# A change to a kernel

A Trainium2 kernel in Tile. Each change is traced through the code before it is run; then its result is given, and at the end why.

## The reference

~~~python
import math
import jax
import jax.numpy as jnp
from jax import lax
import numpy as np
D_MODEL = 1024
BATCH = 1
SEQ = 256
DEPTH = 4
CHUNK = 64
N_MIXERS = 3
N_A = (DEPTH + 2) // 3
N_B = (DEPTH + 1) // 3
N_C = DEPTH // 3
D_FF = 2816
EPS = 1e-6
NEG_INF = -1e30
HEADS_A = 16
HEAD_DIM_A = D_MODEL // HEADS_A
LEFT_CHUNKS = 8
BAND = (LEFT_CHUNKS + 1) * CHUNK
REL_CLIP = 128
GMLP_CHUNK = 128
D_GATE = D_MODEL
GMLP_GROUPS = 8
GMLP_GROUP_DIM = D_GATE // GMLP_GROUPS
HEADS_C = 8
HEAD_DIM_C = D_MODEL // (2 * HEADS_C)
Q_BLOCK = 128
kernel_name = 'hybrid_streaming_interleaved_block'
def rms_norm(x, g):
    xf = x.astype(jnp.float32)
    y = xf * lax.rsqrt(jnp.mean(xf * xf, axis=-1, keepdims=True) + EPS)
    return (y * g.astype(jnp.float32)).astype(x.dtype)
def swiglu(h, w_in, w_out):
    gate, up = jnp.split(h @ w_in, 2, axis=-1)
    return (jax.nn.silu(gate) * up) @ w_out
def mixer_a(h, w_qkv, rel_bias, w_o):
    B, S, D = h.shape
    nc = S // CHUNK
    pad = LEFT_CHUNKS * CHUNK
    q, k, v = jnp.split(h @ w_qkv, 3, axis=-1)
    q = q.reshape(B, nc, CHUNK, HEADS_A, HEAD_DIM_A).transpose(1, 0, 2, 3, 4)
    k = jnp.pad(k.reshape(B, S, HEADS_A, HEAD_DIM_A), ((0, 0), (pad, 0), (0, 0), (0, 0)))
    v = jnp.pad(v.reshape(B, S, HEADS_A, HEAD_DIM_A), ((0, 0), (pad, 0), (0, 0), (0, 0)))
    rel = jnp.clip(pad + jnp.arange(CHUNK)[:, None] - jnp.arange(BAND)[None, :], -REL_CLIP, REL_CLIP) + REL_CLIP
    bias = rel_bias.astype(jnp.float32)[:, rel]
    scale = HEAD_DIM_A ** -0.5
    def one_chunk(args):
        c, qc = args
        start = c * CHUNK
        kb = lax.dynamic_slice_in_dim(k, start, BAND, axis=1)
        vb = lax.dynamic_slice_in_dim(v, start, BAND, axis=1)
        s = jnp.einsum('bqhd,bkhd->bhqk', qc, kb).astype(jnp.float32) * scale + bias
        valid = (start - pad + jnp.arange(BAND)) >= 0
        s = jnp.where(valid, s, NEG_INF)
        p = jax.nn.softmax(s, axis=-1).astype(vb.dtype)
        return jnp.einsum('bhqk,bkhd->bqhd', p, vb)
    o = lax.map(one_chunk, (jnp.arange(nc), q))
    o = o.transpose(1, 0, 2, 3, 4).reshape(B, S, D)
    return o @ w_o
def mixer_b(h, w_in, ln_g, ln_b, w_s, b_s, w_o):
    B, S, _ = h.shape
    n = S // GMLP_CHUNK
    u, v = jnp.split(jax.nn.gelu(h @ w_in, approximate=False), 2, axis=-1)
    vf = v.astype(jnp.float32)
    mu = jnp.mean(vf, axis=-1, keepdims=True)
    var = jnp.mean(jnp.square(vf - mu), axis=-1, keepdims=True)
    v = ((vf - mu) * lax.rsqrt(var + EPS) * ln_g.astype(jnp.float32) + ln_b.astype(jnp.float32)).astype(h.dtype)
    v = v.reshape(B, n, GMLP_CHUNK, GMLP_GROUPS, GMLP_GROUP_DIM)
    causal = jnp.tril(jnp.ones((GMLP_CHUNK, GMLP_CHUNK), dtype=bool))
    w = jnp.where(causal[None], w_s, 0.0)
    sv = jnp.einsum('gts,bnsgc->bntgc', w, v) + b_s.T[None, None, :, :, None]
    y = u * sv.reshape(B, S, D_GATE)
    return y @ w_o
def mixer_c(h, w_qkv, lam, subln_g, w_o, lambda_init):
    B, S, D = h.shape
    nb = S // Q_BLOCK
    q, k, v = jnp.split(h @ w_qkv, 3, axis=-1)
    q = q.reshape(B, nb, Q_BLOCK, HEADS_C, 2, HEAD_DIM_C).transpose(1, 0, 2, 3, 4, 5)
    k = k.reshape(B, S, HEADS_C, 2, HEAD_DIM_C)
    v = v.reshape(B, S, HEADS_C, 2 * HEAD_DIM_C)
    lamf = lam.astype(jnp.float32)
    lam_full = jnp.exp(jnp.sum(lamf[0] * lamf[1])) - jnp.exp(jnp.sum(lamf[2] * lamf[3])) + lambda_init
    slopes = 2.0 ** (-8.0 * (jnp.arange(HEADS_C, dtype=jnp.float32) + 1.0) / HEADS_C)
    kpos = jnp.arange(S)
    scale = HEAD_DIM_C ** -0.5
    def one_block(args):
        blk, qblk = args
        qpos = blk * Q_BLOCK + jnp.arange(Q_BLOCK)
        dist = jnp.abs(qpos[:, None] - kpos[None, :]).astype(jnp.float32)
        alibi = -slopes[:, None, None] * dist
        allowed = kpos[None, :] < (qpos[:, None] // CHUNK + 1) * CHUNK
        s = jnp.einsum('bqhmd,bkhmd->bmhqk', qblk, k).astype(jnp.float32) * scale + alibi
        s = jnp.where(allowed, s, NEG_INF)
        p = jax.nn.softmax(s, axis=-1)
        a = p[:, 0] - lam_full * p[:, 1]
        return jnp.einsum('bhqk,bkhe->bqhe', a.astype(v.dtype), v)
    o = lax.map(one_block, (jnp.arange(nb), q))
    o = o.transpose(1, 0, 2, 3, 4).reshape(B, S, HEADS_C, 2 * HEAD_DIM_C)
    o = rms_norm(o, subln_g) * (1.0 - lambda_init)
    return o.reshape(B, S, D) @ w_o
def setup_inputs(seed: int = 0) -> dict:
    key = jax.random.key(seed)
    ks = jax.random.split(key, 20)
    def nrm(k, shape, scale):
        return jax.random.normal(k, shape, jnp.float32) * scale
    D = D_MODEL
    return {
        'x': nrm(ks[0], (BATCH, SEQ, D), 1.0),
        'norm_g': 1.0 + nrm(ks[1], (DEPTH, 6, D), 0.05),
        'ff1_w_in': nrm(ks[2], (DEPTH, D, 2 * D_FF), D ** -0.5),
        'ff1_w_out': nrm(ks[3], (DEPTH, D_FF, D), D_FF ** -0.5),
        'ff2_w_in': nrm(ks[4], (DEPTH, D, 2 * D_FF), D ** -0.5),
        'ff2_w_out': nrm(ks[5], (DEPTH, D_FF, D), D_FF ** -0.5),
        'a_w_qkv': nrm(ks[6], (N_A, D, 3 * D), D ** -0.5),
        'a_rel_bias': nrm(ks[7], (N_A, HEADS_A, 2 * REL_CLIP + 1), 0.5),
        'a_w_o': nrm(ks[8], (N_A, D, D), D ** -0.5),
        'b_w_in': nrm(ks[9], (N_B, D, 2 * D_GATE), D ** -0.5),
        'b_ln_g': 1.0 + nrm(ks[10], (N_B, D_GATE), 0.05),
        'b_ln_b': nrm(ks[11], (N_B, D_GATE), 0.05),
        'b_w_s': nrm(ks[12], (N_B, GMLP_GROUPS, GMLP_CHUNK, GMLP_CHUNK), GMLP_CHUNK ** -0.5),
        'b_b_s': 1.0 + nrm(ks[13], (N_B, GMLP_GROUPS, GMLP_CHUNK), 0.1),
        'b_w_o': nrm(ks[14], (N_B, D_GATE, D), D_GATE ** -0.5),
        'c_w_qkv': nrm(ks[15], (N_C, D, 3 * D), D ** -0.5),
        'c_lambda': nrm(ks[16], (N_C, 4, HEAD_DIM_C), 0.1),
        'c_subln_g': 1.0 + nrm(ks[17], (N_C, 2 * HEAD_DIM_C), 0.05),
        'c_w_o': nrm(ks[18], (N_C, D, D), D ** -0.5),
    }
def reference(x, norm_g, ff1_w_in, ff1_w_out, ff2_w_in, ff2_w_out, a_w_qkv, a_rel_bias, a_w_o, b_w_in, b_ln_g, b_ln_b, b_w_s, b_b_s, b_w_o, c_w_qkv, c_lambda, c_subln_g, c_w_o):
    for i in range(DEPTH):
        g = norm_g[i]
        x = x + 0.5 * rms_norm(swiglu(rms_norm(x, g[0]), ff1_w_in[i], ff1_w_out[i]), g[1])
        h = rms_norm(x, g[2])
        kind, j = i % N_MIXERS, i // N_MIXERS
        if kind == 0:
            m = mixer_a(h, a_w_qkv[j], a_rel_bias[j], a_w_o[j])
        elif kind == 1:
            m = mixer_b(h, b_w_in[j], b_ln_g[j], b_ln_b[j], b_w_s[j], b_b_s[j], b_w_o[j])
        else:
            lambda_init = 0.8 - 0.6 * math.exp(-0.3 * i)
            m = mixer_c(h, c_w_qkv[j], c_lambda[j], c_subln_g[j], c_w_o[j], lambda_init)
        x = x + rms_norm(m, g[3])
        x = x + 0.5 * rms_norm(swiglu(rms_norm(x, g[4]), ff2_w_in[i], ff2_w_out[i]), g[5])
    return x
_drawn_inputs = setup_inputs
def setup_inputs(seed=0):
    import zlib
    import numpy as np
    out = dict(_drawn_inputs(seed))
    spreads = {}
    factors = {'b_ln_g': 3.789, 'b_ln_b': 3.65}
    for name, (base, spread) in spreads.items():
        noise = np.random.default_rng([zlib.crc32(name.encode()), seed]).standard_normal(out[name].shape)
        drawn = base * np.exp(spread * noise) if base else spread * noise
        out[name] = jnp.asarray(drawn.astype(out[name].dtype))
    for name, factor in factors.items():
        out[name] = (out[name] * factor).astype(out[name].dtype)
    return out
~~~

## The kernel

This version passes the check below.

~~~python
import math
from contextlib import ExitStack
import concourse.bass as bass
import concourse.tile as tile
from concourse import mybir
from concourse._compat import with_exitstack
from concourse.masks import make_identity
F32 = mybir.dt.float32
BF16 = mybir.dt.bfloat16
F32R = mybir.dt.float32r
AF = mybir.ActivationFunctionType
ALU = mybir.AluOpType
AX = mybir.AxisListType
P = 128
D = 1024
S = 256
DEPTH = 4
KD = D // P
DFF = 2816
NJ = DFF // P
EPS = 1e-6
CHUNK = 64
HA = 16
HC = 8
LAMBDA_LAYER = 2
LAMBDA_INIT = 0.8 - 0.6 * math.exp(-0.3 * LAMBDA_LAYER)
WC = 2048
PIECE = 1024
SLOTS = 8
MASKED = -1e30
FAR = 1e32
@with_exitstack
def encoder_trunk_kernel(
    ctx: ExitStack,
    tc: tile.TileContext,
    x_t: bass.AP,
    gains: bass.AP,
    w: bass.AP,
    a_bias: bass.AP,
    b_ln_g: bass.AP,
    b_ln_b: bass.AP,
    b_ws: bass.AP,
    b_bs: bass.AP,
    c_lambda: bass.AP,
    c_subln: bass.AP,
    out: bass.AP,
):
    nc = tc.nc
    const = ctx.enter_context(tc.tile_pool(name="const", bufs=1))
    wpool = ctx.enter_context(tc.tile_pool(name="wpool", bufs=3))
    act = ctx.enter_context(tc.tile_pool(name="act", bufs=1))
    tmp = ctx.enter_context(tc.tile_pool(name="tmp", bufs=2))
    small = ctx.enter_context(tc.tile_pool(name="small", bufs=2))
    pp = ctx.enter_context(tc.tile_pool(name="pp", bufs=3, space=bass.MemoryType.PSUM))
    pst = ctx.enter_context(tc.tile_pool(name="pst", bufs=2, space=bass.MemoryType.PSUM))
    ctx.enter_context(
        tc.manual_schedule(engines={mybir.EngineType.PE, mybir.EngineType.DVE, mybir.EngineType.Activation})
    )
    class Stream:
        def __init__(self):
            self.pieces = {}
            self.raws = []
            self.now = 0
            self.split_next = 0
            self.allowed = SLOTS
            self.held = True
            self.pending = None
        def load(self):
            c = len(self.raws)
            raw = wpool.tile([P, WC], F32, tag="raw", name="w_raw")
            self.raws.append(raw)
            if c > 0:
                nc.sync.dma_start(raw, w[c])
        def split(self):
            i = self.split_next
            self.split_next += 1
            while len(self.raws) <= i // 2:
                self.load()
            raw = self.raws[i // 2][:, (i % 2) * PIECE:(i % 2 + 1) * PIECE]
            hi = wpool.tile([P, PIECE], F32R, tag="hi", name="w_hi", bufs=SLOTS)
            lo = wpool.tile([P, PIECE], F32R, tag="lo", name="w_lo", bufs=SLOTS)
            if i == 0:
                for a in range(0, PIECE, PIECE // 2):
                    self.high(raw, hi, slice(a, a + PIECE // 2))
                    self.low(raw, hi, lo, slice(a, a + PIECE // 2))
            else:
                self.high(raw, hi, slice(0, PIECE))
                self.settle()
                self.pending = (raw, hi, lo, slice(0, PIECE))
            if i % 2 == 1:
                self.raws[i // 2] = None
            self.pieces[i] = (hi, lo)
        def high(self, raw, hi, cols):
            nc.scalar.copy(hi[:, cols], raw[:, cols])
        def low(self, raw, hi, lo, cols):
            nc.vector.tensor_tensor(lo[:, cols], raw[:, cols], hi[:, cols].bitcast(F32), op=ALU.subtract)
        def settle(self):
            if self.pending:
                self.low(*self.pending)
                self.pending = None
        def pump(self, most=None):
            while not self.held and self.split_next < min(self.allowed, 2 * w.shape[0]) and most != 0:
                self.split()
                most = most and most - 1
        def peek(self, ahead=0):
            if self.now + ahead == self.split_next - 1:
                self.settle()
            return self.pieces[self.now + ahead]
        def done(self, n=1, most=None):
            for _ in range(n):
                del self.pieces[self.now]
                self.now += 1
                self.allowed += 1
            self.pump(most)
        def hold(self):
            self.held = True
        def resume(self):
            self.held = False
            self.pump()
    W = Stream()
    def mm3(o, ah, al, bh, bl, start, stop, skip=False):
        nc.tensor.matmul(o, ah, bh, start=start, stop=False, skip_group_check=skip)
        nc.tensor.matmul(o, al, bh, start=False, stop=False, skip_group_check=skip)
        nc.tensor.matmul(o, ah, bl, start=False, stop=stop, skip_group_check=skip)
    def pair():
        return pp.tile([P, 2, 512], F32, tag="pp", name="pp_t")
    def bank():
        return pst.tile([P, 512], F32, tag="pst", name="pst_t")
    xr = act.tile([P, KD, S], F32, tag="xr", name="xr")
    g_sb = const.tile([P, DEPTH, 6, KD], F32, name="g_sb")
    nc.scalar.dma_start(g_sb, gains)
    W.load()
    def load_x(a, b):
        nc.sync.dma_start(xr[:, a:b, :], x_t[:, a:b, :])
    def load_first(a, b):
        nc.sync.dma_start(W.raws[0][:, a:b], w[0][:, a:b])
    load_x(0, 2)
    load_first(0, PIECE // 2)
    load_first(PIECE // 2, PIECE)
    load_x(2, 5)
    load_x(5, KD)
    load_first(PIECE, WC)
    W.load()
    nc.scalar.preload_act_table(AF.Sqrt)
    ident = const.tile([P, P], F32, name="ident")
    make_identity(nc, ident)
    ones = const.tile([P, 2], F32, name="ones")
    nc.vector.memset(ones, 1.0)
    eps_t = const.tile([P, 1], F32, name="eps_t")
    nc.vector.memset(eps_t, EPS)
    filler = const.tile([P, S], BF16, name="filler")
    nc.vector.memset(filler, 1.0)
    for i in (1, 5):
        nc.vector.tensor_scalar_mul(g_sb[:, :, i, :], g_sb[:, :, i, :], 0.5)
    class Warm:
        def __init__(self):
            self.ps = pair()
        def __call__(self, n):
            for _ in range(n):
                nc.tensor.matmul(self.ps[:, 0, 0:S], filler[:, 0:P], filler, start=True, stop=True)
    def column_sums(ps, sq, first, last):
        for h in range(2):
            nc.tensor.matmul(
                ps[:, h:h + 1], sq[:, h * P:(h + 1) * P], ones[:, 0:1],
                start=(first and h == 0), stop=(last and h == 1), skip_group_check=True,
            )
    def inv_sqrt(srcs, n, scale):
        sd = small.tile([P, n], F32, tag=f"sd{n}", name="sd")
        for cols, src, bias in srcs:
            nc.scalar.activation(sd[:, cols], src, AF.Sqrt, bias=bias, scale=scale)
        r = small.tile([P, n], F32, tag=f"rs{n}", name="rs")
        nc.vector.reciprocal(r, sd)
        return r
    def spread(col, ps):
        nc.tensor.matmul(ps, col.broadcast_to([P, P]), ident, start=True, stop=True)
    def spread2(r):
        ps = bank()
        for h in range(2):
            spread(r[:, h:h + 1], ps[:, h * P:(h + 1) * P])
        return ps[:, 0:S]
    class Normed:
        def __init__(self, update, gain):
            self.h = act.tile([P, KD, S], F32R, tag="xh", name="xh")
            self.l = act.tile([P, KD, S], F32R, tag="xl", name="xl")
            acc = tmp.tile([P, 2, S], F32, tag="sqacc", name="sqacc", bufs=1)
            self.acc = acc
            groups = ((0, 1), (1, 2), (2, 4), (4, 6), (6, 8))
            update.multiply(*groups[0])
            for g, (a, b) in enumerate(groups):
                update.add(a, b)
                for k in range(a, b):
                    nc.scalar.activation(self.h[:, k, :], xr[:, k, :], AF.Copy, scale=gain[:, k:k + 1])
                if g > 1:
                    self.square(a - 2)
                if g > 0:
                    self.low(gain, *groups[g - 1])
                if g + 1 < len(groups):
                    update.multiply(*groups[g + 1])
            self.square(KD - 2)
            self.low(gain, *groups[-1])
            nc.vector.tensor_tensor(self.acc, self.acc, self.sq, op=ALU.add)
            nc.vector.tensor_tensor(self.acc[:, 0, :], self.acc[:, 0, :], self.acc[:, 1, :], op=ALU.add)
            W.resume()
        def square(self, a):
            if a == 0:
                nc.scalar.activation(self.acc, xr[:, 0:2, :], AF.Square)
                return
            if a > 2:
                nc.vector.tensor_tensor(self.acc, self.acc, self.sq, op=ALU.add)
            self.sq = tmp.tile([P, 2, S], F32, tag="sq2", name="sq2")
            nc.scalar.activation(self.sq, xr[:, a:a + 2, :], AF.Square)
        def low(self, gain, a, b):
            for k in range(a, b):
                nc.vector.scalar_tensor_tensor(
                    self.l[:, k, :], xr[:, k, :], gain[:, k:k + 1], self.h[:, k, :].bitcast(F32),
                    op0=ALU.mult, op1=ALU.subtract,
                )
        def sums(self, func, keep):
            ps = bank()
            column_sums(ps, self.acc[:, 0, :], True, True)
            if keep:
                self.bias = small.tile([P, 2], F32, tag="epsv", name="epsv", bufs=2)
                nc.vector.tensor_scalar(self.bias, ps[:, 0:2], EPS / D, EPS * EPS, op0=ALU.mult, op1=ALU.add)
            self.tok = inv_sqrt([(slice(0, 2), ps[:, 0:2], eps_t)], 2, 1.0 / D)
            nc.scalar.preload_act_table(func)
        def spread(self):
            ps = spread2(self.tok)
            self.bc = tmp.tile([P, S], F32, tag="rbc", name="rbc", bufs=1)
            nc.scalar.copy(self.bc, ps)
    class Branch:
        def __init__(self, gain):
            self.gain = gain
        def tile_done(self, d, ps):
            if d == 0:
                self.yg = act.tile([P, KD, S], F32, tag="yg", name="yg")
                self.acc = tmp.tile([P, S], F32, tag="ysq", name="ysq", bufs=1)
            sq = tmp.tile([P, S], F32, tag="sq1", name="sq1") if d > 0 else self.acc
            nc.scalar.activation(sq, ps, AF.Square)
            nc.scalar.activation(self.yg[:, d, :], ps, AF.Copy, scale=self.gain[:, d:d + 1])
            if d == KD - 1:
                self.ss = bank()
                column_sums(self.ss, self.acc, True, False)
                self.warm = Warm()
                self.warm(1)
                column_sums(self.ss, sq, False, True)
            elif d > 0:
                nc.vector.tensor_tensor(self.acc, self.acc, sq, op=ALU.add)
        def finish(self, pre=None):
            if pre is None:
                srcs = [(slice(0, 2), self.ss[:, 0:2], eps_t)]
            else:
                srcs = [(slice(h, h + 1), self.ss[:, h:h + 1], pre[:, h:h + 1]) for h in range(2)]
            f = inv_sqrt(srcs, 2, 1.0 / D)
            self.warm(8)
            fb = spread2(f)
            self.warm(12)
            return Update(self.yg, fb)
    class Update:
        def __init__(self, yg, fb):
            self.yg, self.fb, self.t = yg, fb, {}
        def multiply(self, a, b):
            t = tmp.tile([P, 2, S], F32, tag="upd", name="upd")[:, 0:b - a, :]
            nc.vector.tensor_tensor(
                t, self.yg[:, a:b, :], self.fb.unsqueeze(1).broadcast_to([P, b - a, S]), op=ALU.mult
            )
            self.t[a] = t
        def add(self, a, b):
            nc.vector.tensor_tensor(xr[:, a:b, :], xr[:, a:b, :], self.t.pop(a), op=ALU.add)
    LARGE = {"h0": 4 * D, "h1": 2 * D, "l0": 2 * D, "l1": 4 * D}
    def large(tag, shape, dtype=F32):
        t = act.tile([P, LARGE[tag]], dtype, tag=tag, name=tag)
        n = math.prod(shape)
        return t[:, 0:n].rearrange("p (a b) -> p a b", a=shape[0]) if len(shape) > 1 else t[:, 0:n]
    def blocks(piece):
        return [part.rearrange("p (k c) -> p k c", k=KD) for part in piece]
    def project_pair(n, together, between=lambda piece: None, finish=lambda ps: None):
        ps = pair()
        if together:
            ws = [blocks(W.peek(i)) for i in range(4)]
            for k in range(KD):
                for xs in (n.h, n.l):
                    for i in range(4):
                        o = ps[:, i // 2, i % 2 * S:(i % 2 + 1) * S]
                        for part in ws[i] if xs is n.h else ws[i][:1]:
                            nc.tensor.matmul(
                                o, part[:, k, :], xs[:, k, :], start=(k == 0 and i % 2 == 0 and xs is n.h and part is ws[i][0]),
                                stop=(k == KD - 1 and xs is n.l), skip_group_check=True,
                            )
            W.done(4, 2)
        else:
            for i in range(4):
                wh, wl = blocks(W.peek())
                for k in range(KD):
                    mm3(
                        ps[:, i // 2, i % 2 * S:(i % 2 + 1) * S], wh[:, k, :], wl[:, k, :], n.h[:, k, :], n.l[:, k, :],
                        start=(k == 0), stop=(k == KD - 1),
                    )
                between(i)
                if i == 3:
                    finish(ps)
                W.done(1, 2)
        return ps
    def ffn(l, which, update):
        n = Normed(update, g_sb[:, l, 4 * which, :])
        hs = [large(tag, (n, S), F32R) for tag, n in (("h0", 16), ("h1", 6), ("l0", 8), ("l1", 14))]
        def hidden(k, n=1):
            h, l = (hs[0], k) if k < 16 else (hs[1], k - 16), (hs[2], k) if k < 8 else (hs[3], k - 8)
            return [t[:, a:a + n, :] for t, a in (h, l)]
        first = l == 0 and which == 0
        def gate(jp, ps):
            gs = tmp.tile([P, 2, S], F32, tag="gs", name="gs")
            nc.vector.tensor_tensor(gs, ps[:, :, 0:S], n.bc.unsqueeze(1).broadcast_to([P, 2, S]), op=ALU.mult)
            nc.scalar.activation(gs, gs, AF.Silu)
            hf = tmp.tile([P, 2, S], F32, tag="hf", name="hf", bufs=3)
            nc.vector.tensor_tensor(hf, ps[:, :, S:2 * S], gs, op=ALU.mult)
            hh, hl = hidden(2 * jp, 2)
            nc.scalar.copy(hh, hf)
            nc.vector.tensor_tensor(hl, hf, hh.bitcast(F32), op=ALU.subtract)
        held = [None]
        def between(jp):
            def at(i):
                if jp == 1 and i == 0:
                    n.sums(AF.Silu, keep=True)
                if jp == 1 and i == 1:
                    n.spread()
                    gate(0, held[0])
            return at
        for jp in range(NJ // 2):
            ps = project_pair(n, jp == 0 and not first, between(jp))
            if jp == 0:
                held[0] = ps
            else:
                gate(jp, ps)
        nc.scalar.preload_act_table(AF.Sqrt)
        br = Branch(g_sb[:, l, 4 * which + 1, :])
        b = 0
        for d in range(KD):
            o = pair()[:, 0, 0:S]
            for k in range(NJ):
                wh, wl = blocks(W.peek())
                hh, hl = hidden(k)
                mm3(o, wh[:, b, :], wl[:, b, :], hh[:, 0, :], hl[:, 0, :], start=(k == 0), stop=(k == NJ - 1))
                b += 1
                if b == KD:
                    if d == KD - 1 and k == NJ - 1:
                        W.hold()
                    W.done()
                    b = 0
            br.tile_done(d, o)
        return br.finish(n.bias)
    def project_out(parts, gain, between=lambda k: None):
        br = Branch(gain)
        ws = [blocks(W.peek(e)) for e in range(4)]
        os = [ps[:, e, 0:S] for ps in (pair(), pair()) for e in range(2)]
        for k in range(KD):
            between(k)
            oh, ol = parts(k)
            for (wh, wl), o in zip(ws, os):
                nc.tensor.matmul(o, wh[:, k, :], oh, start=(k == 0), stop=False, skip_group_check=True)
                nc.tensor.matmul(o, wl[:, k, :], oh, start=False, stop=False, skip_group_check=True)
            for (wh, wl), o in zip(ws, os):
                nc.tensor.matmul(o, wh[:, k, :], ol, start=False, stop=(k == KD - 1), skip_group_check=True)
            if k >= 4:
                W.pump(1)
        W.done(4, 2)
        for d in range(4):
            br.tile_done(d, os[d])
        for d in range(4, KD):
            o = pair()[:, 0, 0:S]
            wh, wl = blocks(W.peek())
            for k in range(KD):
                oh, ol = parts(k)
                mm3(o, wh[:, k, :], wl[:, k, :], oh, ol, start=(k == 0), stop=(k == KD - 1))
            if d == KD - 1:
                W.hold()
            br.tile_done(d, o)
            W.done(1, 2 if d < KD - 2 else 0)
        return br.finish()
    def joined(early, outs):
        def parts(k, n=None):
            return [x[:, k % 4] if n is None else x[:, k % 4:k % 4 + n] for x in (early if k < 4 else outs)]
        return parts
    class Wide:
        def __init__(self, n, done):
            self.n, self.done = n, done
        def block(self, piece, kk):
            wh, wl = [part.rearrange("p (k c) -> p k c", k=2)[:, kk % 2, :] for part in piece]
            for xs, ws, first in ((self.n.h, wh, True), (self.n.h, wl, False), (self.n.l, wh, False)):
                for t in range(2):
                    nc.tensor.matmul(
                        self.ps[:, t, :], xs[:, kk, t * P:(t + 1) * P], ws,
                        start=(kk == 0 and first), stop=(kk == KD - 1 and xs is self.n.l), skip_group_check=True,
                    )
        def run(self, between=lambda q: None, most=2):
            self.ps = pair()
            for q in range(4):
                for kk in (2 * q, 2 * q + 1):
                    self.block(W.peek(), kk)
                if q == 3:
                    self.done()
                between(q)
                W.done(1, most)
    BLOCKS = ((0, 0), (1, 1), (1, 0))
    def scale_qk(n, ps):
        qk = tmp.tile([P, 4, S], F32, tag="qk", name="qk")
        nc.vector.tensor_tensor(
            qk, ps.rearrange("p e (u t) -> p (e u) t", u=2), n.bc.unsqueeze(1).broadcast_to([P, 4, S]), op=ALU.mult
        )
        return qk
    def scores(q, k):
        sc = pair()
        for n, (qt, kt) in enumerate(BLOCKS):
            for m in range(2):
                rows = slice(m * 64, (m + 1) * 64)
                nc.tensor.matmul(
                    sc[:, m, n * P:(n + 1) * P], q[rows, qt * P:(qt + 1) * P], k[rows, kt * P:(kt + 1) * P],
                    start=True, stop=True,
                )
        return sc
    def soft_exp(s, scale):
        nm = small.tile([P, 2, 2], F32, tag="nm", name="nm")
        nc.vector.tensor_reduce(nm[:, :, 0], s[:, :, 0:P], axis=AX.X, op=ALU.max, negate=True)
        nc.vector.tensor_reduce(nm[:, :, 1], s[:, :, P:3 * P], axis=AX.X, op=ALU.max, negate=True)
        if scale != 1.0:
            nc.vector.tensor_scalar_mul(nm, nm, scale)
        sums = small.tile([P, 2, 2], F32, tag="sums", name="sums")
        e = tmp.tile([P, 2, 3 * P], F32, tag="hf", name="ex", bufs=3)
        for m in range(2):
            for qt, cols in ((0, slice(0, P)), (1, slice(P, 3 * P))):
                nc.scalar.activation(
                    e[:, m, cols], s[:, m, cols], AF.Exp, bias=nm[:, m, qt:qt + 1], scale=scale,
                    accum_out=sums[:, m, qt:qt + 1],
                )
        return e, sums
    def inverse(sums):
        r = small.tile([P, 2, 2], F32, tag="rsum", name="rsum")
        nc.vector.reciprocal(r, sums)
        return r
    def transpose_probs(p, dst):
        ps = bank()
        for blk, at in ((0, 0), (2, 1), (1, 2)):
            nc.tensor.transpose(ps[:, at * P:(at + 1) * P], p[:, blk * P:(blk + 1) * P], ident)
        nc.scalar.copy(dst, ps[:, 0:3 * P])
    def attention(n, softmax, transposes, v_done, mix, prepare=lambda: None):
        wide = Wide(n, lambda: None)
        wide.run()
        ps_v = wide.ps
        qk, sc, pending, probs = {}, [], {}, {}
        def early(j):
            if j == 0:
                n.sums(AF.Exp, keep=False)
                v_done(0, ps_v)
            if j == 1:
                n.spread()
            if j == 2:
                prepare()
        def finish(t):
            probs[t] = pending.pop(t)()
        def quarter(i, j):
            if j == 0:
                sc.extend(scores(qk[i][:, 2 * e, :], qk[i][:, 2 * e + 1, :]) for e in range(2))
            if j in (1, 2) and i > 0:
                transposes(2 * i - 3 + j, probs.pop(2 * i - 3 + j))
            if j in (0, 1):
                pending[2 * i + j] = softmax(2 * i + j, sc.pop(0))
            if j in (1, 3):
                finish(2 * i + j // 2)
        def scaled(i):
            def at(ps):
                qk[i] = scale_qk(n, ps)
            return at
        project_pair(n, False, early, scaled(0))
        last = KD // 2 - 1
        for i in range(last):
            project_pair(n, False, lambda j: quarter(i, j), scaled(i + 1))
        def late(j):
            quarter(last, j)
            mix(j)
        wide.done = lambda: v_done(1, wide.ps)
        wide.run(late, 0)
        def rest():
            for e in range(2):
                transposes(2 * last + e, probs.pop(2 * last + e))
        return rest
    def mixer_a(l, i, update):
        n = Normed(update, g_sb[:, l, 2, :])
        pt = []
        for tag, heads in (("h0", 10), ("h1", 4)):
            t = large(tag, (heads, 3 * P))
            pt += [t[:, h, :] for h in range(heads)]
        t = act.tile([P, 2, 3 * P], F32, tag="yg", name="pt")
        pt += [t[:, h, :] for h in range(2)]
        rest = large("l1", (4 * D,))
        v = rest[:, 2 * D:4 * D].rearrange("p (t c) -> p t c", t=2)
        bias = [large("l0", (2 * D,)), rest[:, 0:2 * D]]
        bias = [b.rearrange("p (h b k) -> p h b k", h=HA // 2, b=2) for b in bias]
        for a in range(0, HA, 4):
            b = bias[a // 8][:, a % 8:a % 8 + 4]
            nc.scalar.dma_start(b, a_bias[i, :, a:a + 4])
            nc.gpsimd.memset(b[0:CHUNK, :, 0, CHUNK:P], MASKED)
        def softmax(t, sc):
            s = tmp.tile([P, 2, 3 * P], F32, tag="gs", name="s")
            b = bias[t // 4][:, 2 * t % 8:2 * t % 8 + 2]
            nc.vector.scalar_tensor_tensor(
                s[:, :, 0:P], sc[:, :, 0:P], 0.125, b[:, :, 0, :], op0=ALU.mult, op1=ALU.add
            )
            nc.vector.scalar_tensor_tensor(
                s[:, :, P:3 * P], sc[:, :, P:3 * P], 0.125, b.rearrange("p h b k -> p h (b k)"),
                op0=ALU.mult, op1=ALU.add,
            )
            ex, sums = soft_exp(s, 1.0)
            def finish():
                r = inverse(sums)
                for m in range(2):
                    nc.vector.tensor_scalar_mul(ex[:, m, 0:P], ex[:, m, 0:P], r[:, m, 0:1])
                    nc.vector.tensor_scalar_mul(ex[:, m, P:3 * P], ex[:, m, P:3 * P], r[:, m, 1:2])
                return ex
            return finish
        def transposes(t, ex):
            for m in range(2):
                transpose_probs(ex[:, m, :], pt[2 * t + m])
        def v_done(c, ps):
            for t in range(2):
                nc.scalar.activation(v[:, t, c * 512:(c + 1) * 512], ps[:, t, :], AF.Copy, scale=n.tok[:, t:t + 1])
        early, outs = [], []
        def apply(tp):
            ps = pair()
            for e in range(2):
                for m in range(2):
                    h = 2 * (tp + e) + m
                    rows, cols = slice(m * 64, (m + 1) * 64), slice(h * 64, (h + 1) * 64)
                    nc.tensor.matmul(ps[rows, e, 0:S], v[:, 0, cols], pt[h][:, 0:S], start=True, stop=False)
                    nc.tensor.matmul(ps[rows, e, P:S], v[:, 1, cols], pt[h][:, S:3 * P], start=False, stop=True)
            return ps[:, :, 0:S]
        parts = joined(early, outs)
        def split(tp, src):
            oh, ol = parts(tp, 2)
            nc.scalar.copy(oh, src)
            nc.vector.tensor_tensor(ol, src, oh.bitcast(F32), op=ALU.subtract)
        def mix(j):
            if j == 0:
                t = large("l0", (KD, S), F32R)
                early.extend((t[:, 0:4], t[:, 4:8]))
            if j in (0, 2):
                split(j, apply(j))
        def between(k):
            if k == 0:
                outs.extend(
                    act.tile([P, 4, S], F32R, tag=tag, name=name) for tag, name in (("xh", "oh"), ("xl", "ol"))
                )
            if k == 1:
                late()
            if k == 2:
                split(4, apply(4))
            if k == 3:
                split(6, apply(6))
            if k == 6:
                nc.scalar.preload_act_table(AF.Sqrt)
        late = attention(n, softmax, transposes, v_done, mix)
        return project_out(parts, g_sb[:, l, 3, :], between)
    def mixer_b(l, i, update):
        n = Normed(update, g_sb[:, l, 2, :])
        v = large("l0", (2, D))
        mb = large("l1", (4, D))
        lng, lnb = mb[:, 0, :], mb[:, 1, :]
        bs, ws = [mb[:, a, :].rearrange("p (g t) -> p g t", g=KD) for a in (2, 3)]
        nc.scalar.dma_start(ws, b_ws[i])
        nc.scalar.dma_start(lng, b_ln_g[i].unsqueeze(0).broadcast_to([P, D]))
        nc.scalar.dma_start(lnb, b_ln_b[i].unsqueeze(0).broadcast_to([P, D]))
        nc.scalar.dma_start(mb[:, 2, :], b_bs[i].unsqueeze(0).broadcast_to([P, D]))
        nc.gpsimd.affine_select(
            ws, ws, pattern=[[0, KD], [1, P]], compare_op=ALU.is_ge, fill=0.0, base=0, channel_multiplier=-1
        )
        st = small.tile([P, 2, 2, 6], F32, tag="bnst", name="bnst", bufs=1)
        mv = small.tile([P, 2, 2], F32, tag="mv", name="mv", bufs=1)
        def v_done(c, ps):
            for t in range(2):
                nc.scalar.activation(v[:, t, c * 512:(c + 1) * 512], ps[:, t, :], AF.Gelu, scale=n.tok[:, t:t + 1])
                nc.vector.bn_stats(st[:, t, c, :], v[:, t, c * 512:(c + 1) * 512])
        wide = Wide(n, lambda: None)
        wide.run()
        ps_v = wide.ps
        def between(q):
            if q == 0:
                n.sums(AF.Gelu, keep=False)
            if q == 1:
                n.spread()
                v_done(0, ps_v)
        wide.done = lambda: v_done(1, wide.ps)
        wide.run(between)
        for t in range(2):
            nc.vector.bn_aggr(mv[:, t, :], st[:, t, :, :])
        r = inv_sqrt([(slice(0, 2), mv[:, :, 1], eps_t)], 2, 1.0)
        nc.scalar.preload_act_table(AF.Gelu)
        us = act.tile([P, KD, S], F32, tag="yg", name="us")
        y = mb[:, 0:2, :].rearrange("p a (g t) -> p (a g) t", t=S)
        oh, ol = large("h0", (KD, S), F32R), large("h1", (KD, S), F32R)
        def split(jp):
            js = slice(2 * jp, 2 * jp + 2)
            nc.vector.tensor_tensor(y[:, js, :], y[:, js, :], us[:, js, :], op=ALU.mult)
            nc.scalar.copy(oh[:, js, :], y[:, js, :])
            nc.vector.tensor_tensor(ol[:, js, :], y[:, js, :], oh[:, js, :].bitcast(F32), op=ALU.subtract)
        def mix(jp):
            ps = pair()
            for e in range(2):
                g = 2 * jp + e
                for t in range(2):
                    nc.tensor.matmul(
                        ps[:, e, t * P:(t + 1) * P], v[:, t, g * P:(g + 1) * P], ws[:, g, :], start=True, stop=True
                    )
            for e in range(2):
                g = 2 * jp + e
                nc.vector.tensor_tensor(
                    y[:, g, :].rearrange("p (n t) -> p n t", n=2), ps[:, e, 0:S].rearrange("p (n t) -> p n t", n=2),
                    bs[:, g:g + 1, :].broadcast_to([P, 2, P]), op=ALU.add,
                )
        for jp in range(KD // 2):
            ps = pair()
            for e in range(2):
                wh, wl = blocks(W.peek())
                for k in range(KD):
                    mm3(ps[:, e, 0:S], wh[:, k, :], wl[:, k, :], n.h[:, k, :], n.l[:, k, :], start=(k == 0), stop=(k == KD - 1))
                if e == 0 and jp < 2:
                    t = jp
                    nc.vector.tensor_scalar(
                        v[:, t, :], v[:, t, :], mv[:, t, 0:1], r[:, t:t + 1], op0=ALU.subtract, op1=ALU.mult
                    )
                    nc.vector.tensor_tensor(v[:, t, :], v[:, t, :], lng, op=ALU.mult)
                    nc.vector.tensor_tensor(v[:, t, :], v[:, t, :], lnb, op=ALU.add)
                if jp >= 2:
                    mix(2 * (jp - 2) + e)
                    if (jp, e) != (3, 1):
                        split(2 * (jp - 2) + e)
                W.done(1, 2 if jp < 3 else 0)
            u = us[:, 2 * jp:2 * jp + 2, :]
            nc.vector.tensor_tensor(u, ps[:, :, 0:S], n.bc.unsqueeze(1).broadcast_to([P, 2, S]), op=ALU.mult)
            nc.scalar.activation(u, u, AF.Gelu)
        split(3)
        nc.scalar.preload_act_table(AF.Sqrt)
        return project_out(lambda k: (oh[:, k, :], ol[:, k, :]), g_sb[:, l, 3, :])
    def mixer_c(l, i, update):
        n = Normed(update, g_sb[:, l, 2, :])
        pt = large("h0", (HC, 3 * P))
        early, outs = large("h1", (KD, S), F32R), []
        early = [early[:, 0:4], early[:, 4:8]]
        v = large("l0", (2, D))
        mb = large("l1", (4 * D,))
        o = mb[:, 0:2 * D].rearrange("p (g t c) -> p g t c", g=4, t=2)
        dist = mb[:, 2 * D:2 * D + 3 * P].rearrange("p (b k) -> p b k", b=3)
        for b, (qt, kt) in enumerate(BLOCKS):
            nc.gpsimd.iota(
                dist[:, b, :], pattern=[[-1, P]], base=(qt - kt) * P, channel_multiplier=1,
                allow_small_or_imprecise_dtypes=True,
            )
        nc.scalar.activation(dist, dist, AF.Abs)
        nc.gpsimd.memset(dist[0:CHUNK, 0:2, CHUNK:P], FAR)
        lam_in = mb[:, 3 * D:3 * D + 2 * P]
        nc.scalar.dma_start(lam_in, c_lambda[i].unsqueeze(0).broadcast_to([P, 256]))
        lam_in = lam_in.rearrange("p (a b d) -> p a b d", a=2, b=2)
        lam_p = mb[:, 3 * D + 2 * P:3 * D + 3 * P].rearrange("p (a d) -> p a d", a=2)
        sub_g = small.tile([P, 1], F32, tag="sub_g", name="sub_g", bufs=1)
        nc.scalar.dma_start(sub_g, c_subln[i])
        lam = small.tile([P, 1], F32, tag="lam", name="lam", bufs=1)
        def prepare():
            nc.vector.tensor_tensor(lam_p, lam_in[:, :, 0, :], lam_in[:, :, 1, :], op=ALU.mult)
            lam_e = small.tile([P, 2], F32, tag="lam_e", name="lam_e", bufs=1)
            nc.vector.reduce_sum(lam_e, lam_p, axis=AX.X)
            nc.scalar.activation(lam_e, lam_e, AF.Exp)
            nc.vector.tensor_tensor(lam, lam_e[:, 0:1], lam_e[:, 1:2], op=ALU.subtract)
            nc.vector.tensor_scalar_add(lam, lam, LAMBDA_INIT)
            nc.vector.tensor_scalar_mul(sub_g, sub_g, 1.0 - LAMBDA_INIT)
        def softmax(h, sc):
            slope = 2.0 ** (-8.0 * (h + 1) / HC)
            s = tmp.tile([P, 2, 3 * P], F32, tag="gs", name="s")
            nc.vector.scalar_tensor_tensor(
                s, dist.rearrange("p b k -> p (b k)").unsqueeze(1).broadcast_to([P, 2, 3 * P]), -8.0 * slope,
                sc[:, :, 0:3 * P], op0=ALU.mult, op1=ALU.add,
            )
            ex, sums = soft_exp(s, 0.125)
            def finish():
                r = inverse(sums)
                rl = small.tile([P, 2], F32, tag="rl", name="rl")
                nc.vector.tensor_scalar_mul(rl, r[:, 1, :], lam)
                for qt, cols in ((0, slice(0, P)), (1, slice(P, 3 * P))):
                    nc.vector.tensor_scalar_mul(ex[:, 1, cols], ex[:, 1, cols], rl[:, qt:qt + 1])
                    nc.vector.scalar_tensor_tensor(
                        ex[:, 0, cols], ex[:, 0, cols], r[:, 0, qt:qt + 1], ex[:, 1, cols], op0=ALU.mult, op1=ALU.subtract
                    )
                return ex
            return finish
        def transposes(h, ex):
            transpose_probs(ex[:, 0, :], pt[:, h, :])
        def v_done(c, ps):
            for t in range(2):
                nc.scalar.activation(v[:, t, c * 512:(c + 1) * 512], ps[:, t, :], AF.Copy, scale=n.tok[:, t:t + 1])
        def apply(g):
            ps = pair()[:, :, 0:2 * P]
            for t in range(2):
                for e in range(2):
                    cols = slice((2 * g + e) * P, (2 * g + e + 1) * P)
                    dst = ps[:, t, e * P:(e + 1) * P]
                    nc.tensor.matmul(dst, pt[:, 2 * g + e, t * P:(t + 1) * P], v[:, 0, cols], start=True, stop=(t == 0))
                    if t == 1:
                        nc.tensor.matmul(dst, pt[:, 2 * g + e, S:3 * P], v[:, 1, cols], start=False, stop=True)
            sq = tmp.tile([P, 2, 2 * P], F32, tag="upd", name="sqo")
            nc.scalar.activation(sq, ps, AF.Square)
            nc.scalar.copy(o[:, g], ps)
            nc.vector.reduce_sum(ss[:, 4 * g:4 * g + 4], sq.rearrange("p t (e c) -> p (t e) c", e=2), axis=AX.X)
        def normed(a, b):
            r = inv_sqrt([(slice(0, 4 * (b - a)), ss[:, 4 * a:4 * b], eps_t)], 4 * (b - a), 1.0 / P)
            for g in range(a, b):
                og = o[:, g].rearrange("p t (e c) -> p (t e) c", e=2)
                rg = r[:, 4 * (g - a):4 * (g - a) + 4]
                nc.vector.tensor_tensor(og, og, rg.unsqueeze(2).broadcast_to([P, 4, P]), op=ALU.mult)
        parts = joined(early, outs)
        def split(g):
            ps = bank()
            for e in range(2):
                for t in range(2):
                    nc.tensor.transpose(ps[:, (2 * e + t) * P:(2 * e + t + 1) * P], o[:, g, t, e * P:(e + 1) * P], ident)
            oh, ol = parts(2 * g, 2)
            ps = ps.rearrange("p (e t) -> p e t", e=2)
            nc.scalar.activation(oh, ps, AF.Copy, scale=sub_g)
            nc.vector.scalar_tensor_tensor(ol, ps, sub_g, oh.bitcast(F32), op0=ALU.mult, op1=ALU.subtract)
        def mix(j):
            if j < 2:
                apply(j)
            if j == 2:
                nc.scalar.preload_act_table(AF.Sqrt)
                normed(0, 2)
            if j == 3:
                split(0)
                split(1)
        def between(k):
            if k == 0:
                outs.extend(
                    act.tile([P, 4, S], F32R, tag=tag, name=name) for tag, name in (("xh", "oh"), ("xl", "ol"))
                )
            if k == 1:
                apply(2)
                late()
            if k == 2:
                apply(3)
                normed(2, 3)
                normed(3, 4)
            if k == 3:
                split(2)
            if k == 5:
                split(3)
        ss = small.tile([P, 16], F32, tag="sso", name="sso", bufs=1)
        late = attention(n, softmax, transposes, v_done, mix, prepare)
        return project_out(parts, g_sb[:, l, 3, :], between)
    mixers = (mixer_a, mixer_b, mixer_c)
    def update(a, b):
        if a in (1, 2):
            W.split()
    update.multiply = lambda a, b: None
    update.add = update
    for l in range(DEPTH):
        update = ffn(l, 0, update)
        update = mixers[l % 3](l, l // 3, update)
        update = ffn(l, 1, update)
    update.multiply(0, 2)
    for a in range(0, KD, 2):
        if a + 2 < KD:
            update.multiply(a + 2, a + 4)
        update.add(a, a + 2)
        nc.sync.dma_start(out[:, a:a + 2, :], xr[:, a:a + 2, :])
def _lay_out(i):
    import numpy as np
    def rows(a):
        return np.ascontiguousarray(a)
    def narrow(w):
        return w.reshape(KD, P, KD // 2, 2, P).transpose(2, 1, 3, 0, 4).reshape(-1, P, WC)
    def wide(w):
        return w.reshape(2, 4, P, 2, 512).transpose(3, 0, 2, 1, 4).reshape(-1, P, WC)
    def two(w, tiles):
        return w.reshape(KD, P, 2, tiles, P).transpose(3, 1, 2, 0, 4).reshape(-1, P, WC)
    def deep(w):
        return w.reshape(NJ, P, KD, P).transpose(2, 0, 1, 3).reshape(-1, 16, P, P).transpose(0, 2, 1, 3).reshape(-1, P, WC)
    def attn(w):
        v = wide(w[:, 2 * D:])
        return [v[:2], two(w[:, :2 * D], KD), v[2:]]
    parts = []
    for l in range(DEPTH):
        j = l // 3
        parts += [two(i["ff1_w_in"][l], NJ), deep(i["ff1_w_out"][l])]
        if l % 3 == 0:
            parts += attn(i["a_w_qkv"][j]) + [narrow(i["a_w_o"][j])]
        elif l % 3 == 1:
            parts += [wide(i["b_w_in"][j][:, D:]), narrow(i["b_w_in"][j][:, :D]), narrow(i["b_w_o"][j])]
        else:
            parts += attn(i["c_w_qkv"][j]) + [narrow(i["c_w_o"][j])]
        parts += [two(i["ff2_w_in"][l], NJ), deep(i["ff2_w_out"][l])]
    rel = np.arange(P)[:, None] - np.arange(P)[None, :]
    rel = np.stack([np.clip(rel, -128, 128), np.clip(rel + P, -128, 128)], axis=1) + 128
    bias = i["a_rel_bias"][:, :, rel].transpose(0, 2, 1, 3, 4)
    return {
        "x_t": rows(i["x"].reshape(S, KD, P).transpose(2, 1, 0)),
        "gains": rows(i["norm_g"].reshape(DEPTH, 6, KD, P).transpose(3, 0, 1, 2)),
        "w": np.concatenate(parts),
        "a_bias": rows(bias),
        "b_ln_g": rows(i["b_ln_g"]),
        "b_ln_b": rows(i["b_ln_b"]),
        "b_ws": rows(i["b_w_s"].transpose(0, 3, 1, 2)),
        "b_bs": rows(i["b_b_s"].reshape(-1, D)),
        "c_lambda": rows(i["c_lambda"].reshape(-1, 256)),
        "c_subln": rows(i["c_subln_g"].reshape(-1, P, 1)),
    }
def kernel(**inputs):
    import numpy as np
    import concourse.bacc as bacc
    from concourse.bass_utils import run_bass_kernel_spmd
    laid = _lay_out({k: np.asarray(v) for k, v in inputs.items()})
    nc = bacc.Bacc("TRN2", target_bir_lowering=False, num_devices=1)
    arrays, args = {}, []
    for name, a in laid.items():
        arrays[f"in_{name}"] = a
        args.append(nc.dram_tensor(f"in_{name}", a.shape, mybir.dt.from_np(a.dtype), kind="ExternalInput").ap())
    args.append(nc.dram_tensor("out_y", (P, KD, S), F32, kind="ExternalOutput").ap())
    with tile.TileContext(nc) as tc:
        encoder_trunk_kernel(tc, *args)
    r = run_bass_kernel_spmd(nc, [arrays], core_ids=[0])
    y = r.results[0]["out_y"]
    return np.ascontiguousarray(y.transpose(2, 1, 0)).reshape(1, S, D)
~~~

## The check

Each version is built for the chip and then run in the instruction-level simulator with its race detector on. The run must end, and the outputs must be finite and agree with the reference within bounds. A version can fail by a data race, a semaphore race, a deadlock, NaN or inf, wrong values, a read of memory that it has not written, or a refusal by the build. The simulator fills memory that was never written with NaN and refuses most reads of bytes that still belong to an earlier tile. Tile gives a tile its slot at its first write; tiles of one tag take their slots in the order in which the code first writes them, while other ready work may be reordered; a deadlock over slots is found when the kernel is built.

## Change 1, to the kernel above

~~~diff
--- before.py
+++ after.py
@@ -111,6 +111,8 @@
                 del self.pieces[self.now]
                 self.now += 1
                 self.allowed += 1
+            if most == 0:
+                self.settle()
             self.pump(most)
         def hold(self):
             self.held = True
@@ -362,9 +364,10 @@
                 nc.tensor.matmul(o, wh[:, k, :], ol, start=False, stop=(k == KD - 1), skip_group_check=True)
             if k >= 4:
                 W.pump(1)
-        W.done(4, 2)
+        W.settle()
         for d in range(4):
             br.tile_done(d, os[d])
+        W.done(4, 2)
         for d in range(4, KD):
             o = pair()[:, 0, 0:S]
             wh, wl = blocks(W.peek())
@@ -374,7 +377,7 @@
             if d == KD - 1:
                 W.hold()
             br.tile_done(d, o)
-            W.done(1, 2 if d < KD - 2 else 0)
+            W.done(1, max(0, KD - 2 - d))
         return br.finish()
     def joined(early, outs):
         def parts(k, n=None):
@@ -396,9 +399,9 @@
             for q in range(4):
                 for kk in (2 * q, 2 * q + 1):
                     self.block(W.peek(), kk)
+                between(q)
                 if q == 3:
                     self.done()
-                between(q)
                 W.done(1, most)
     BLOCKS = ((0, 0), (1, 1), (1, 0))
     def scale_qk(n, ps):
@@ -474,8 +477,18 @@
         for i in range(last):
             project_pair(n, False, lambda j: quarter(i, j), scaled(i + 1))
         def late(j):
-            quarter(last, j)
+            if j == 0:
+                sc.extend(scores(qk[last][:, 2 * e, :], qk[last][:, 2 * e + 1, :]) for e in range(2))
+            if j < 2:
+                transposes(2 * last - 2 + j, probs.pop(2 * last - 2 + j))
+            if j == 0:
+                for t in (2 * last, 2 * last + 1):
+                    pending[t] = softmax(t, sc.pop(0))
+            if j == 1:
+                finish(2 * last)
             mix(j)
+            if j == 2:
+                finish(2 * last + 1)
         wide.done = lambda: v_done(1, wide.ps)
         wide.run(late, 0)
         def rest():
@@ -627,14 +640,16 @@
                     )
                     nc.vector.tensor_tensor(v[:, t, :], v[:, t, :], lng, op=ALU.mult)
                     nc.vector.tensor_tensor(v[:, t, :], v[:, t, :], lnb, op=ALU.add)
+                if e == 1:
+                    u = us[:, 2 * jp:2 * jp + 2, :]
+                    nc.vector.tensor_tensor(u, ps[:, :, 0:S], n.bc.unsqueeze(1).broadcast_to([P, 2, S]), op=ALU.mult)
+                    nc.scalar.activation(u, u, AF.Gelu)
                 if jp >= 2:
-                    mix(2 * (jp - 2) + e)
-                    if (jp, e) != (3, 1):
-                        split(2 * (jp - 2) + e)
-                W.done(1, 2 if jp < 3 else 0)
-            u = us[:, 2 * jp:2 * jp + 2, :]
-            nc.vector.tensor_tensor(u, ps[:, :, 0:S], n.bc.unsqueeze(1).broadcast_to([P, 2, S]), op=ALU.mult)
-            nc.scalar.activation(u, u, AF.Gelu)
+                    m = 2 * (jp - 2) + e
+                    mix(m)
+                    if m > 0:
+                        split(m - 1)
+                W.done(1, 2 if jp < 2 else 0)
         split(3)
         nc.scalar.preload_act_table(AF.Sqrt)
         return project_out(lambda k: (oh[:, k, :], ol[:, k, :]), g_sb[:, l, 3, :])
@@ -661,13 +676,14 @@
         sub_g = small.tile([P, 1], F32, tag="sub_g", name="sub_g", bufs=1)
         nc.scalar.dma_start(sub_g, c_subln[i])
         lam = small.tile([P, 1], F32, tag="lam", name="lam", bufs=1)
+        eps_s = small.tile([P, 4, 2, 2], F32, tag="eps_s", name="eps_s", bufs=1)
         def prepare():
             nc.vector.tensor_tensor(lam_p, lam_in[:, :, 0, :], lam_in[:, :, 1, :], op=ALU.mult)
             lam_e = small.tile([P, 2], F32, tag="lam_e", name="lam_e", bufs=1)
             nc.vector.reduce_sum(lam_e, lam_p, axis=AX.X)
             nc.scalar.activation(lam_e, lam_e, AF.Exp)
-            nc.vector.tensor_tensor(lam, lam_e[:, 0:1], lam_e[:, 1:2], op=ALU.subtract)
-            nc.vector.tensor_scalar_add(lam, lam, LAMBDA_INIT)
+            nc.vector.tensor_tensor(lam, lam_e[:, 1:2], lam_e[:, 0:1], op=ALU.subtract)
+            nc.vector.tensor_scalar_add(lam, lam, -LAMBDA_INIT)
             nc.vector.tensor_scalar_mul(sub_g, sub_g, 1.0 - LAMBDA_INIT)
         def softmax(h, sc):
             slope = 2.0 ** (-8.0 * (h + 1) / HC)
@@ -678,13 +694,15 @@
             )
             ex, sums = soft_exp(s, 0.125)
             def finish():
-                r = inverse(sums)
-                rl = small.tile([P, 2], F32, tag="rl", name="rl")
-                nc.vector.tensor_scalar_mul(rl, r[:, 1, :], lam)
+                r = small.tile([P, 2], F32, tag="rl", name="rl")
+                nc.vector.reciprocal(r, sums[:, 1, :])
+                nc.vector.scalar_tensor_tensor(r, r, lam, sums[:, 0, :], op0=ALU.mult, op1=ALU.mult)
+                nc.vector.scalar_tensor_tensor(
+                    eps_s[:, h // 2, :, h % 2], sums[:, 0, :], P * EPS, sums[:, 0, :], op0=ALU.mult, op1=ALU.mult
+                )
                 for qt, cols in ((0, slice(0, P)), (1, slice(P, 3 * P))):
-                    nc.vector.tensor_scalar_mul(ex[:, 1, cols], ex[:, 1, cols], rl[:, qt:qt + 1])
                     nc.vector.scalar_tensor_tensor(
-                        ex[:, 0, cols], ex[:, 0, cols], r[:, 0, qt:qt + 1], ex[:, 1, cols], op0=ALU.mult, op1=ALU.subtract
+                        ex[:, 0, cols], ex[:, 1, cols], r[:, qt:qt + 1], ex[:, 0, cols], op0=ALU.mult, op1=ALU.add
                     )
                 return ex
             return finish
@@ -707,7 +725,10 @@
             nc.scalar.copy(o[:, g], ps)
             nc.vector.reduce_sum(ss[:, 4 * g:4 * g + 4], sq.rearrange("p t (e c) -> p (t e) c", e=2), axis=AX.X)
         def normed(a, b):
-            r = inv_sqrt([(slice(0, 4 * (b - a)), ss[:, 4 * a:4 * b], eps_t)], 4 * (b - a), 1.0 / P)
+            cols = slice(4 * a, 4 * b)
+            eps = eps_s.rearrange("p g t e -> p (g t e)")
+            nc.vector.tensor_tensor(ss[:, cols], ss[:, cols], eps[:, cols], op=ALU.add)
+            r = inv_sqrt([(slice(0, 4 * (b - a)), ss[:, cols], 0.0)], 4 * (b - a), 1.0 / P)
             for g in range(a, b):
                 og = o[:, g].rearrange("p t (e c) -> p (t e) c", e=2)
                 rg = r[:, 4 * (g - a):4 * (g - a) + 4]
@@ -730,18 +751,18 @@
                 normed(0, 2)
             if j == 3:
                 split(0)
-                split(1)
         def between(k):
             if k == 0:
                 outs.extend(
                     act.tile([P, 4, S], F32R, tag=tag, name=name) for tag, name in (("xh", "oh"), ("xl", "ol"))
                 )
             if k == 1:
+                split(1)
                 apply(2)
                 late()
             if k == 2:
+                normed(2, 3)
                 apply(3)
-                normed(2, 3)
                 normed(3, 4)
             if k == 3:
                 split(2)
~~~

### Trace

1. Hunks in the diff's order:
 - `Stream.done`: adds `settle()` when `most == 0`; touches `raw`, `hi` and `lo`.
 - `project_out`: `W.settle()`, then four `tile_done`, then `W.done(4, 2)`.
 - Tail of `project_out`: pump counts become 2, 1, 0, 0 for d = 4..7.
 - `Wide.run`: `between(q)` now precedes `self.done()`; touches the `pp` pair `wide.ps`.
 - `late`: both last softmaxes at j=0, transposes at j=0 and 1, finishes at j=1 and 2; tags `hf`, `gs`, `sums`, `nm`, `pp`, `pst`.
 - `mixer_b`: Gelu of u moves inside e == 1, `split` lags `mix` by one, pump is 0 from jp=2.
 - `mixer_c`: new `eps_s`, negated `lam`, unnormalised probabilities, new `normed`, `split(1)` moved to k=1, `normed(2, 3)` moved ahead of `apply(3)`.

2. Does `settle()` in `done` subtract something not yet made? `pending` is set only after `self.high(raw, hi, ...)`, so the `hi` copy and the `raw` load are already issued. `settle` clears `pending`, so no `lo` is written twice. It only moves earlier, and `lo` first writes stay in piece order. Closed.

3. Can `peek` meet a missing piece? `allowed - now` is 8.
 - In `mixer_b`, jp 0 and 1 refill to 8. The four `done(1, 0)` of jp 2 and 3 leave 4.
 - `project_out` peeks 0..3: exactly those 4. `peek(3)` equals `split_next - 1`, and any pending low is already settled.
 - `W.pump(1)` at k=4..7 adds 4, giving 8. `done(4, 2)` leaves 4, then 6.
 - d=4: 5+2=7. d=5: 6+1=7. d=6: 6. d=7: 5, with hold set. `most and most - 1` turns 1 into 0, so the loop stops.
 - The next `Normed` resumes and fills to 8 before its four peeks.
 - Attention's `wide.run(late, 0)` also leaves 4. Piece i reuses the slot of piece i-8, whose matmuls are issued before `now` passes it. No shortage and no slot cycle.

4. Moving `tile_done` ahead of `W.done(4, 2)`: is something d=4 needs now late? With 8 present in the k loop, the d=4 piece was split at k=4. `W.settle()` closes the last low. The `os` pairs are read by Square and Copy before any later pair needs their slots. This holds.

5. `wide.ps` now lives through `between(3)`. Three `pp` slots exist.
 - At late j=0, `wide.ps` takes one and the two scores take the others; the last `project_pair` tile was read by `scale_qk`.
 - `apply(0)` is a fourth tile. It needs softmax 6 to have read its scores, and those DVE reads are issued before `mix(0)`.
 - `mix(1)` takes the slot freed by softmax 7.
 - At j=3, mixer_c uses only `bank()`. `wide.done` then reads `wide.ps` before `project_out` writes its pairs.
 No PE instruction waits on a reader issued behind it.

6. Tags in `late`, with last = 3. Probs 4 and 5 were finished at `quarter(2, 1)` and `quarter(2, 3)`.
 - j=0 transposes 4, then writes `ex` 6 and 7. Live tiles are 5, 6, 7: three `hf` slots. `ex` 7 takes the slot of 4, whose PE readers are already issued and depend on an earlier finish.
 - `sums` has two slots: 5 is finished, so 6 and 7 fit. `gs` needs two as well.
 - j=1 transposes 5 and finishes 6; j=2 finishes 7. `rest()` at k=1 pops 6 and 7, both present.
 - `apply(2)` in mixer_c at k=1 needs heads 4 and 5, transposed at j=0 and 1. In mixer_a, the `l0` tile of early outputs replaces bias for t<4, last read in quarter 1.
 The order is complete.

7. `mixer_b`: m runs 0..3. m=1 does split 0, m=2 split 1, m=3 split 2, then `split(3)`.
 - Split 2 reads `us[4:6]`, from jp=2. Split 3 reads `us[6:8]`, now produced at jp=3, e=1.
 - `mix(0)` needs both normalised v rows, done at jp 0 and 1. y overlays lng and lnb, whose last reads are at jp=1, in the same tracked tile. Closed.

8. `mixer_c` arithmetic. `lam` is exp(second) - exp(first) - LAMBDA_INIT, that is, minus lambda.
 - r = lam·s0/s1; the probabilities become e0 - lambda·e1·s0/s1, which is s0 times the reference difference.
 - Sum of squares grows by s0²; `eps_s` adds P·EPS·s0²; the scale 1/P gives s0²(mean + EPS). The reciprocal root cancels s0.
 - Is s0 on the right partition? `sums` rows are queries, and `o` rows are queries for block t. Agreed.
 - Index: ss column is 4g+2t+e; `eps_s[:, h // 2, :, h % 2]` flattened as (g t e) is the same.

9. Are `eps_s` bytes written before the read? `normed(0, 2)` at j=2 reads columns 0..7, heads 0..3, finished by quarter 1. `normed(2, 3)` reads heads 4 and 5, and `normed(3, 4)` heads 6 and 7, finished at j=1 and 2. `ss[8:12]` comes from `apply(2)` at k=1, `ss[12:16]` from `apply(3)` just before its `normed`. All written.

10. Operands: `scalar_tensor_tensor` takes two SBUF tensors of equal partitions with an immediate or [P, 1] scalar, matching the Trainium skill's VectorE page on scalar operands. Bias 0.0 in `activation` is a plain number, and the ScalarE page allows immediate bias. Sqrt inputs are positive because s0 > 0.

11. `split(1)` at k=1 writes early tiles k=2 and 3, first read at k=2. Its bank is one of two, released by its own two readers before `late()` needs many more. Closed.

12. Space in bytes per partition, with 32-byte padding: const 1856, wpool 90112, act 81920, tmp 37888, small 992 + 64 = 1056. The sum is 212832 against 212992 (208 KiB, which the SBUF page gives as approximate). It fits by a narrow margin against that approximate figure. Any unseen constant allocation would narrow that.

13. Weighing: the riskiest new access is `normed` reading `eps_s`, closed by the finish calls at j=1 and j=2. The next risk is the 64-byte growth, which the sum admits. No wait cycle, unwritten read or algebraic slip was found. The forecast is a pass, with the narrow space margin as the main doubt.

Verdict before the run: it passes the check (chance of passing: 84 in 100).

### Result

The version passed the check.

## Why change 1 passed

A near version gave wrong values:

~~~text
output 0 (1, 256, 1024): relative error 2.020e-01 (under 2e-2 is asked for); farthest at (0, 37, 858): 0.8261086940765381 for -2.2089593410491943
~~~

From that version to this one:

~~~diff
--- before.py
+++ after.py
@@ -646,9 +646,9 @@
                     nc.scalar.activation(u, u, AF.Gelu)
                 if jp >= 2:
-                    mix(2 * (jp - 2) + e)
-                    if jp + e > 2:
-                        split(jp + e - 3)
+                    m = 2 * (jp - 2) + e
+                    mix(m)
+                    if m > 0:
+                        split(m - 1)
                 W.done(1, 2 if jp < 2 else 0)
-        split(2)
         split(3)
         nc.scalar.preload_act_table(AF.Sqrt)
~~~

The easiest place to break is the lagged `split` in `mixer_b`. `split` updates `y` in place: `nc.vector.tensor_tensor(y[:, js, :], y[:, js, :], us[:, js, :], op=ALU.mult)`, then rebuilds `oh` and `ol`. Each block must therefore pass through it exactly once, after its own `mix`.

The line that keeps this right is `split(m - 1)`, with `m = 2 * (jp - 2) + e`. m runs 0, 1, 2, 3, giving splits 0, 1, 2, and the closing `split(3)` makes four.

The near version used `split(jp + e - 3)` under `if jp + e > 2`. Its (jp, e) pairs (2, 1), (3, 0), (3, 1) give splits 0, 0, 1, then 2 and 3. Block 0 is split twice, so groups 0 and 1 are multiplied by u twice and project_out reads them so. That is finite and fully ordered, which fits its message of relative error 2.020e-01. The printed lines fix this cause, since the two versions differ in nothing else. The farthest element alone names no block, because later layers spread the error.

The rule, that an in-place multiply must run once per block, comes from the code.

In `mixer_c`, scaling by the first softmax sum is exact: `eps_s` adds P·EPS times its square, so the later normalisation cancels it.

On a chip. No chip run of this version is shown, and a pass in the simulator leaves that open.

The trace in hindsight. The forecast was right. Step 7 decided it: it ran m through 0..3 and listed splits 0, 1, 2, then 3, each once, which is exactly what the near version lacked. Steps 8 and 9 properly closed the epsilon algebra and its first writes.

Step 11 is false in "before `late()` needs many more": in `mixer_c`, `late()` transposes heads 6 and 7 with one `bank()` each, so two.

Step 12's sum recounts to 212832 bytes, just within the approximate 208 KiB. Its doubt about an unseen constant allocation is settled: the build accepted the kernel.

To carry over. When a loop's lagging in-place step gets a new index, list the index for every trip and the tail calls, and check that each block is processed exactly once after its producer.
